# A change to a kernel

A Trainium2 kernel in raw Bass. Each change is traced through the code before it is run; then its result is given, and at the end why.

## The inputs

From the reference program:

~~~python
D_MODEL = 1024
BATCH = 1
SEQ = 1024
DEPTH = 1
ATT_HEADS = 8
ATT_KV_HEADS = 2
ATT_GROUP = ATT_HEADS // ATT_KV_HEADS
ATT_HEAD_DIM = 64
WINDOW = 128
ATT_BLOCK = 128
ROPE_THETA = 500000.0
ROPE_DIM = ATT_HEAD_DIM // 4
DN_HEADS = 4
DN_KEY_DIM = 128
DN_VAL_DIM = 128
DN_CONV = 4
DN_CHUNK = 64
ATT_Q_W = ATT_HEADS * ATT_HEAD_DIM
ATT_KV_W = ATT_KV_HEADS * ATT_HEAD_DIM
DN_QK_W = DN_HEADS * DN_KEY_DIM
DN_V_W = DN_HEADS * DN_VAL_DIM
DN_QKV_W = 2 * DN_QK_W + DN_V_W
MIX_W = ATT_Q_W + DN_V_W
IN_W = ATT_Q_W + 2 * ATT_KV_W + DN_QKV_W + DN_V_W + 2 * DN_HEADS
IN_SPLITS = (ATT_Q_W,
             ATT_Q_W + ATT_KV_W,
             ATT_Q_W + 2 * ATT_KV_W,
             ATT_Q_W + 2 * ATT_KV_W + DN_QKV_W,
             ATT_Q_W + 2 * ATT_KV_W + DN_QKV_W + DN_V_W,
             ATT_Q_W + 2 * ATT_KV_W + DN_QKV_W + DN_V_W + DN_HEADS)
PEER_HEADS = 8
PEER_KEYS = 128
PEER_EXPERTS = PEER_KEYS * PEER_KEYS
PEER_QDIM = 256
PEER_HALF = PEER_QDIM // 2
def setup_inputs(seed: int = 0):
    key = jax.random.key(seed)
    ks = jax.random.split(key, 17)
    f32 = jnp.float32
    def nrm(k, shape, scale):
        return jax.random.normal(k, shape, f32) * scale
    def gain(k, shape):
        return 1.0 + 0.02 * jax.random.normal(k, shape, f32)
    return {
        'x': nrm(ks[0], (BATCH, SEQ, D_MODEL), 1.0),
        'norm1_w': gain(ks[1], (DEPTH, D_MODEL)),
        'w_in': nrm(ks[2], (DEPTH, D_MODEL, IN_W), D_MODEL ** -0.5),
        'att_q_norm': gain(ks[3], (DEPTH, ATT_HEAD_DIM)),
        'att_k_norm': gain(ks[4], (DEPTH, ATT_HEAD_DIM)),
        'att_sinks': nrm(ks[5], (DEPTH, ATT_HEADS), 0.5),
        'dn_conv_w': nrm(ks[6], (DEPTH, DN_CONV, DN_QKV_W), DN_CONV ** -0.5),
        'dn_A_log': jnp.log(jax.random.uniform(ks[7], (DEPTH, DN_HEADS), f32, 1.0, 16.0)),
        'dn_dt_bias': 1.0 + 0.1 * jax.random.normal(ks[8], (DEPTH, DN_HEADS), f32),
        'dn_out_norm': gain(ks[9], (DEPTH, DN_VAL_DIM)),
        'w_out': nrm(ks[10], (DEPTH, MIX_W, D_MODEL), MIX_W ** -0.5),
        'norm2_w': gain(ks[11], (DEPTH, D_MODEL)),
        'peer_w_query': nrm(ks[12], (DEPTH, D_MODEL, PEER_HEADS * PEER_QDIM), D_MODEL ** -0.5),
        'peer_sub_keys1': nrm(ks[13], (DEPTH, PEER_KEYS, PEER_HALF), PEER_HALF ** -0.5),
        'peer_sub_keys2': nrm(ks[14], (DEPTH, PEER_KEYS, PEER_HALF), PEER_HALF ** -0.5),
        'peer_expert_down': nrm(ks[15], (DEPTH, PEER_EXPERTS, D_MODEL), D_MODEL ** -0.5),
        'peer_expert_up': nrm(ks[16], (DEPTH, PEER_EXPERTS, D_MODEL), PEER_HEADS ** -0.5),
    }
def setup_inputs(seed=0):
    import zlib
    import numpy as np
    out = dict(_drawn_inputs(seed))
    spreads = {}
    factors = {'att_q_norm': 6.416,
     'att_k_norm': 6.986,
     'att_sinks': 200.0,
     'dn_dt_bias': 37.891,
     'dn_out_norm': 9.298,
     'dn_A_log': 4.795,
     'norm2_w': 9.699}
    for name, (base, spread) in spreads.items():
        noise = np.random.default_rng([zlib.crc32(name.encode()), seed]).standard_normal(out[name].shape)
        drawn = base * np.exp(spread * noise) if base else spread * noise
        out[name] = jnp.asarray(drawn.astype(out[name].dtype))
    for name, factor in factors.items():
        out[name] = (out[name] * factor).astype(out[name].dtype)
    return out
~~~

## The kernel

This version passes the check below. Parts that the changes do not touch are left out, as marked.

~~~python
from contextlib import ExitStack
import numpy as np
import concourse.bass as bass
from concourse import mybir
F32 = mybir.dt.float32
U32 = mybir.dt.uint32
ALU = mybir.AluOpType
ACT = mybir.ActivationFunctionType
AX = mybir.AxisListType
P = 128
SEQ, D = 1024, 1024
TILES, KT = SEQ // P, D // P
AH, KVH, HD, ROPE = 8, 2, 64, 16
DH, DK, CONV = 4, 128, 4
QK_W = (AH + KVH) * HD
DN0 = QK_W + KVH * HD
GATE0 = DN0 + 3 * DH * DK
BETA0 = GATE0 + DH * DK
# ... lines 19 to 25 stand in the diff
LEVELS = 7
RING = 8
# ... lines 28 to 30 left out
NW = 2
DIAGS = 16
# ... lines 33 to 35 left out
C_ID, C_ONE, C_TRI, C_LEV = 0, P, 2 * P, 3 * P
C_M0 = C_LEV + LEVELS * P
C_M1 = C_M0 + 2 * P
C_IOTA = C_M1 + 2 * P
C_EPS = C_IOTA + TOPK
# ... lines 41 to 57 stand in the diff
        def sem(name):
            return ctx.enter_context(nc.semaphore(name))
        def steps(name, n):
            return Steps(sem(name), n)
        down_ring = sb("down_ring", [P, RING, D])
        up_ring = sb("up_ring", [P, RING, D])
        wring = sb("wring", [P, NW, KT * CH])
# ... lines 65 to 67 left out
        xt = sb("xt", [P, D + ROPE])
        hT = sb("hT", [P, KT, P])
        proj = sb("proj", [P, IN_W])
# ... lines 71 to 73 left out
        bufA = sb("bufA", [P, 2048])
        bufB = sb("bufB", [P, 2048])
        st = sb("st", [P, 96])
        gs = sb("gs", [P, 24, DH])
        cin = sb("cin", [P, 12, CONV - 1 + P])
        ya = sb("ya", [P, 12, P])
        yb = sb("yb", [P, 12, P])
        state = sb("state", [P, DH, P])
        mix = sb("mix", [P, D])
# ... lines 83 to 101 left out
        W = ctx.enter_context(nc.psum_tensor("W", [P, 6, 512], F32))
# ... lines 103 to 106 left out
        eps = cst[:, C_EPS:C_EPS + 1]
        norm1 = col[:, K_N1:K_N1 + KT]
# ... lines 109 to 128 left out
        dec = proj[:, 0:512].rearrange("p (h i) -> p h i", h=DH)
        lm = proj[:, DN0:DN0 + 1024].rearrange("p (n h i) -> p n h i", n=2, h=DH)
        intra = proj[:, DN0 + 1024:DN0 + 1536].rearrange("p (h i) -> p h i", h=DH)
        sabf = mix[:, 0:256].rearrange("p (s m) -> p s m", s=2)
# ... lines 133 to 138 stand in the diff
            return ap.rearrange("p a b -> p (a b)")
        def over_last(ap, n):
            return ap.unsqueeze(2).broadcast_to([P, ap.shape[1], n])
# ... lines 142 to 144 left out
        x_in = sem("x_in")
        w_in = [sem(f"w_in{i}") for i in range(NW)]
        down_in = [sem(f"down_in{i}") for i in range(RING)]
# ... lines 148 to 157 stand in the diff
        GT = steps("gate_step", 21)
        SG = steps("silu_gate", 1)
        CO = steps("core_step", 18)
        LV = steps("level_step", 4 * LEVELS)
        LM = steps("level_mask", LEVELS)
        OU = steps("out_step", 9)
# ... lines 164 to 167 left out
        idx_ready = sem("idx_ready")
        handed = sem("handed")
        handed_late = sem("handed_late")
        down_free = sem("down_free")
        gelu_done = sem("gelu_done")
        wgt_done = sem("wgt_done")
        diag_done = sem("diag_done")
        up_free = sem("up_free")
        out_ready = sem("out_ready")
# ... lines 177 to 245 stand in the diff
            for reg in (tile_no, late_no, down_no, up_no):
                pool.reg_mov(reg, DIAGS - RING if reg is up_no else 0)
            def wait_next(sem_, reg):
                pool.reg_add(reg, reg, 1)
                pool.wait_ge(consts_in, 48)
                pool.wait_ge(sem_, reg)
# ... lines 252 to 261 left out
            def tile(last):
                for k in range(SLOTS):
                    if k + DOT_LEAD < SLOTS or not last:
                        down((k + DOT_LEAD) % SLOTS)
                    if k == HALF:
                        wait_next(handed_late, late_no)
                    wait_next(up_free, up_no)
# ... lines 269 to 273 left out
            tile(True)
        @block.tensor
# ... lines 276 to 308 stand in the diff
                last.then_inc(DN.sem, 1)
                pe.wait_ge(AT.sem, AT.upto(t, 8))
                transposes(bank(0), [flat(qk2[:, 2 * j:2 * j + 2, :]) for j in range(4)])
                pe.transpose(W[:, 1, 0:P], flat(qk2[:, AH:AH + KVH, :]), ident).then_inc(AT.sem, 1)
            def scores_seg(t):
                pe.wait_ge(AT.sem, AT.upto(t, 11))
# ... lines 315 to 321 left out
            def pv_seg(t):
# ... lines 323 to 335 left out
            def qk_norm_seg(t):
# ... lines 337 to 343 left out
            def decay_seg(t):
# ... lines 345 to 349 left out
                pe.matmul(W[:, 1, :], ones, flat(db), start=True, stop=True).then_inc(GT.sem, 1)
            def core_a(t):
                for hh in range(DH):
                    pe.matmul(bank(2)[:, hh, :], ya[:, 4 + hh, :], ya[:, 4 + hh, :], start=True, stop=True)
                for hh in range(DH):
                    last = pe.matmul(bank(3)[:, hh, :], ya[:, 4 + hh, :], ya[:, hh, :], start=True, stop=True)
                last.then_inc(CO.sem, 1)
# ... lines 357 to 363 stand in the diff
                for hh in range(DH):
                    last = pe.matmul(bank(0)[:, hh, :], ya[:, hh, :], state[:, hh, :], start=True, stop=True)
                last.then_inc(CO.sem, 1)
            def level(m):
                def seg(t):
                    pe.wait_ge(LM.sem, LM.upto(t, m + 1))
                    if m:
                        pe.wait_ge(LV.sem, LV.upto(t, 4 * m))
                    else:
                        pe.wait_ge(CO.sem, CO.upto(t, 4))
                    for hh in range(DH):
                        last = pe.matmul(bank(2)[:, hh, :], lm[:, m % 2, hh, :], inv[:, hh, :], start=True, stop=True)
                    last.then_inc(LV.sem, 1)
                    pe.wait_ge(LV.sem, LV.upto(t, 4 * m + 2))
                    for hh in range(DH):
                        last = pe.matmul(bank(4)[:, hh, :], yy[:, hh, :], invT[:, hh, :], start=True, stop=True)
                    if m < LEVELS - 1:
                        for hh in range(DH):
                            last = pe.matmul(bank(3)[:, hh, :], invT[:, hh, :], yy[:, hh, :], start=True, stop=True)
                    last.then_inc(LV.sem, 1)
# ... lines 384 to 395 left out
            def mix_seg(t):
                pe.wait_ge(CO.sem, CO.upto(t, 18))
                transposes(bank(0), [mix[:, P * j:P * j + P] for j in range(4)])
                transposes(bank(1), [mix[:, P * j:P * j + P] for j in range(4, 8)]).then_inc(OU.sem, 1)
# ... lines 400 to 406 stand in the diff
                transposes(bank(0), [h2[:, P * j:P * j + P] for j in range(4)])
                transposes(bank(1), [h2[:, P * j:P * j + P] for j in range(4, 8)]).then_inc(OU.sem, 1)
            def query(c):
# ... lines 410 to 421 stand in the diff
                                         for j in range(4)]).then_inc(QT.sem, 1)
                pe.wait_ge(QT.sem, QT.upto(t, 2 * c + 2))
                for j in range(4):
                    last = pe.matmul(W[:, 2 + c, P * j:P * j + P], bufB[:, CH * c + P * j:CH * c + P * j + P],
                                     keysT[:, j % 2, :], start=True, stop=True)
# ... lines 427 to 444 stand in the diff
                                         start=k == 0, stop=k == SLOTS - 1)
                    last.then_inc(up_free, 1)
            interleaved(pe, segments, slots)
        @block.scalar
        def _(act):
# ... lines 450 to 477 stand in the diff
                for g in range(3):
                    last = act.copy(cin[:, 4 * g:4 * g + 4, CONV - 1:], bank(2 + g))
                last.then_inc(DN.sem, 1)
                act.wait_ge(AT.sem, AT.upto(t, 9))
                act.copy(qT[:, :, :], bank(0)).then_inc(AT.sem, 1)
            def scores_seg(t):
                act.wait_ge(AT.sem, AT.upto(t, 16))
                for hh in range(AH):
                    act.activation(bufA[:, 256 * hh:256 * hh + 256], bufA[:, 256 * hh:256 * hh + 256], ACT.Exp,
                                   bias=st[:, 40 + hh:41 + hh], accum_out=st[:, 56 + hh:57 + hh])
                act.activation(st[:, 64:72], st[:, 48:56], ACT.Exp).then_inc(AT.sem, 1)
            def pv_seg(t):
# ... lines 490 to 493 left out
            def qk_norm_seg(t):
# ... lines 495 to 499 left out
                act.activation(yb[:, 0:8, :], W[:, 2:4, :].rearrange("p b (n i) -> p (b n) i", n=4), ACT.Sqrt,
                               bias=eps).then_inc(DN.sem, 1)
# ... lines 502 to 505 left out
            def decay_seg(t):
# ... lines 507 to 514 left out
            def none(t):
                pass
            def level(m):
                def seg(t):
                    act.wait_ge(LV.sem, LV.upto(t, 4 * m + 1))
                    act.copy(yy[:, :, :], bank(2)).then_inc(LV.sem, 1)
# ... lines 521 to 533 left out
            def norm2_seg(t):
                act.wait_ge(OU.sem, OU.upto(t, 3))
                act.activation(h, x2[:, :], ACT.Square, accum_out=st[:, 80:81]).then_inc(OU.sem, 1)
                act.wait_ge(OU.sem, OU.upto(t, 4))
                act.activation(st[:, 81:82], st[:, 80:81], ACT.Sqrt, bias=eps, scale=1.0 / D).then_inc(OU.sem, 1)
                act.wait_ge(OU.sem, OU.upto(t, 8))
                for g in range(2):
                    last = act.copy(hT[:, 4 * g:4 * g + 4, :], bank(g))
                last.then_inc(OU.sem, 1)
# ... lines 543 to 549 stand in the diff
                return seg
# ... lines 551 to 571 stand in the diff
        @block.vector
# ... lines 573 to 583 stand in the diff
            dve.memset(v2[:, :, :], 0.0).then_inc(cleared, 1)
            dve.memset(cin[:, :, :], 0.0).then_inc(cleared, 1)
# ... lines 586 to 588 left out
            dve.tensor_scalar(gs[:, 22, :], gs[:, 23, :], -1.0, None, ALU.mult).then_inc(negA.sem, 1)
            dve.wait_ge(negA.sem, 2)
            dve.wait_ge(cleared, 4)
            def norm1_seg(t):
                dve.wait_ge(N1.sem, N1.upto(t, 2))
                dve.reciprocal(st[:, 2:3], st[:, 1:2]).then_inc(N1.sem, 1)
                dve.wait_ge(N1.sem, N1.upto(t, 5))
                for g in range(2):
# ... lines 597 to 602 stand in the diff
                dve.wait_ge(AT.sem, AT.upto(t, 1))
                dve.tensor_reduce(st[:, 10:20], h[:, 0:QK_W].rearrange("p (n d) -> p n d", d=HD), AX.X,
                                  ALU.add).then_inc(AT.sem, 1)
                dve.wait_ge(AT.sem, AT.upto(t, 3))
                dve.reciprocal(st[:, 30:40], st[:, 20:30]).then_inc(AT.sem, 1)
                dve.wait_ge(AT.sem, AT.upto(t, 4))
                qk3 = qk.rearrange("p (n d) -> p n d", d=HD)
                dve.tensor_tensor(qk3, proj[:, 0:QK_W].rearrange("p (n d) -> p n d", d=HD),
                                  over_last(st[:, 30:40], HD), ALU.mult).then_inc(AT.sem, 1)
# ... lines 612 to 619 left out
                dve.wait_ge(AT.sem, AT.upto(t, 6))
# ... lines 621 to 625 left out
                last.then_inc(AT.sem, 1)
                dve.wait_ge(AT.sem, AT.upto(t, 7))
                dve.tensor_tensor(x12[:, :, 0, :], rope_c[:, :, 0, :], rope_s[:, :, 1, :], ALU.subtract)
# ... lines 629 to 635 stand in the diff
                dve.wait_ge(MV.sem, MV.upto(t, 1))
                dve.tensor_copy(v2[:, 1, :], proj[:, QK_W:QK_W + P])
# ... lines 638 to 644 stand in the diff
                    last = dve.scalar_tensor_tensor(
                        out=s3[:, 2 * b:2 * b + 2, :], in0=bank(2 + b, 2), scalar=HD ** -0.5,
                        in1=over_mid(cst[:, c0:c0 + 2 * P], 2), op0=ALU.mult, op1=ALU.add)
                last.then_inc(AT.sem, 1)
                dve.wait_ge(AT.sem, AT.upto(t, 13))
                dve.tensor_reduce(st[:, 72:80], s3, AX.X, ALU.max).then_inc(AT.sem, 1)
                dve.wait_ge(AT.sem, AT.upto(t, 14))
                dve.tensor_tensor(st[:, 72:80], st[:, 72:80], sinks, ALU.max).then_inc(AT.sem, 1)
                dve.wait_ge(AT.sem, AT.upto(t, 15))
# ... lines 654 to 659 left out
            def conv_seg(t):
# ... lines 661 to 669 left out
                for i in range(2, CONV + 1):
                    dve.wait_ge(DN.sem, DN.upto(t, 2 * i))
                    dve.tensor_tensor(ya[:, :, :], ya[:, :, :], yb[:, :, :], ALU.add).then_inc(DN.sem, 1)
                    if i < CONV:
                        dve.wait_ge(DN.sem, DN.upto(t, 2 * i + 1))
                        tap(yb, i).then_inc(DN.sem, 1)
                dve.wait_ge(AT.sem, AT.upto(t, 19))
                dve.wait_ge(PT.sem, PT.upto(t, 4))
                dve.tensor_tensor(mix[:, 0:512].rearrange("p (n d) -> p n d", d=HD), bank(0, AH),
                                  over_last(st[:, 72:80], HD), ALU.mult).then_inc(PT.sem, 1)
            def qk_norm_seg(t):
                dve.wait_ge(DN.sem, DN.upto(t, 13))
                dve.reciprocal(yb[:, 0:8, :], yb[:, 0:8, :]).then_inc(DN.sem, 1)
# ... lines 683 to 685 left out
                dve.tensor_tensor(ya[:, 4:8, :], ya[:, 4:8, :], yb[:, 4:8, :], ALU.mult).then_inc(DN.sem, 1)
            def decay_seg(t):
# ... lines 688 to 733 left out
            def core_a(t):
# ... lines 735 to 751 left out
            def level(m):
                def seg(t):
                    if m < LEVELS - 1:
                        masked(t, m + 1).then_inc(LM.sem, 1)
                    dve.wait_ge(LV.sem, LV.upto(t, 4 * m + 3))
                    if m < LEVELS - 1:
                        dve.tensor_tensor(inv, inv, bank(3), ALU.subtract)
                    dve.tensor_tensor(invT, invT, bank(4), ALU.subtract).then_inc(LV.sem, 1)
                return seg
            def core_b(t):
# ... lines 762 to 766 left out
                dve.tensor_tensor(state[:, :, :], state[:, :, :], bank(4), ALU.add).then_inc(CO.sem, 1)
                dve.wait_ge(CO.sem, CO.upto(t, 12))
                dve.tensor_reduce(gs[:, 20, :], o_sq, AX.X, ALU.add).then_inc(CO.sem, 1)
                dve.wait_ge(CO.sem, CO.upto(t, 14))
                dve.reciprocal(gs[:, 20, :], gs[:, 21, :]).then_inc(CO.sem, 1)
                dve.wait_ge(CO.sem, CO.upto(t, 15))
                dve.tensor_tensor(o_dn, o_dn, over_last(gs[:, 20, :], P), ALU.mult).then_inc(CO.sem, 1)
                dve.wait_ge(CO.sem, CO.upto(t, 16))
                dve.tensor_tensor(o_dn, o_dn, over_mid(dn_w, DH), ALU.mult).then_inc(CO.sem, 1)
# ... lines 776 to 782 stand in the diff
                dve.reciprocal(st[:, 82:83], st[:, 81:82]).then_inc(OU.sem, 1)
                dve.wait_ge(OU.sem, OU.upto(t, 6))
                dve.scalar_tensor_tensor(out=h2[:, :], in0=x2[:, :], scalar=st[:, 82:83], in1=norm2,
                                         op0=ALU.mult, op1=ALU.mult).then_inc(OU.sem, 1)
            s_in = flat(W[:, 2:6, :]).rearrange("p (n k) -> p n k", k=NKEY)
            def top(c):
# ... lines 789 to 791 left out
                own = proj[:, 1024:2048].rearrange("p (s m k) -> p s m k", s=2, k=TOPK)
# ... lines 793 to 797 left out
                def seg(t):
                    def after(k):
                        wait_before_max(TK, t, 15 * c + k)
# ... lines 801 to 864 left out
                    dve.scalar_tensor_tensor(out=idx[:, mine], in0=pick[:, 0, mine], scalar=float(NKEY),
                                             in1=pick[:, 1, mine], op0=ALU.mult, op1=ALU.add).then_inc(TK.sem, 1)
                return seg
            def gate_seg(t):
# ... lines 869 to 871 left out
                dve.tensor_reduce(gsum[:, 0, :], gates[:, :, :], AX.X, ALU.add).then_inc(SM.sem, 1)
                dve.wait_ge(SM.sem, SM.upto(t, 3))
                dve.reciprocal(gsum[:, 1, :], gsum[:, 0, :]).then_inc(SM.sem, 1)
# ... lines 875 to 907 stand in the diff
            dve.sem_inc(down_free, RING)
            interleaved(dve, segments, slots, DOT_LEAD, hand, final)
def kernel(x, norm1_w, w_in, att_q_norm, att_k_norm, att_sinks, dn_conv_w, dn_A_log, dn_dt_bias, dn_out_norm,
# ... lines 911 to 920 left out
    consts = np.concatenate(
# ... lines 922 to 924 left out
    def chunks(w):
# ... lines 926 to 931 left out
    arrays = {
# ... lines 933 to 936 left out
        "rows": np.concatenate([np.tile(att_q_norm[0], AH), np.tile(att_k_norm[0], KVH), dn_dt_bias[0], dn_A_log[0],
# ... lines 938 to 943 left out
    nc = bacc.Bacc("TRN2", target_bir_lowering=False, num_devices=1)
    arrays = {n: np.ascontiguousarray(a) for n, a in arrays.items()}
# ... lines 946 to 951 stand in the diff
~~~

## The check

Each version is built for the chip and then run in the instruction-level simulator with its race detector on. The run must end, and the outputs must be finite and agree with the reference within bounds. A version can fail by a data race, a semaphore race, a deadlock, NaN or inf, wrong values, a read of memory that it has not written, or a refusal by the build. The simulator fills memory that was never written with NaN and refuses most reads of bytes that still belong to an earlier tile.

## Change 1, to the kernel above

~~~diff
--- before.py
+++ after.py
@@ -19,7 +19,6 @@
 IN_W = BETA0 + 2 * DH
 CH = 512
 N_IN, N_OUT, N_QRY = -(-IN_W // CH), D // CH, 4
-CHUNKS = N_IN + N_OUT + N_QRY
 PH, NKEY, TOPK = 8, 128, 16
 SLOTS = PH * TOPK
 EPS = 1e-6
@@ -41,17 +40,59 @@
 C_W = C_EPS + 1
 K_N1, K_CONV, K_KEYS = 0, KT, KT + CONV * 12
 K_W = K_KEYS + 2 * NKEY
-SEG_SLOTS = ([4, 2] + [4] * N_IN + [4, 6, 4, 4, 6, 4] + [2] * LEVELS + [4, 4, 2, 4, 4]
-             + [4] * N_QRY + [4, 8, 8, 2])
-assert sum(SEG_SLOTS) == SLOTS and all(n % 2 == 0 for n in SEG_SLOTS)
+OWN, BOTH, LOADED = "own", "both", "loaded"
+SEG_SLOTS = {
+    OWN: [4, 2] + [4] * N_IN + [4, 4, 4, 4, 4, 4] + [4, 2] * 3 + [4] + [4, 2, 2, 4, 4] + [4] * N_QRY + [4, 6, 6, 4],
+    BOTH: [4, 4, 2, 2] + [2, 2] * N_IN + [2, 4, 4, 4, 4, 4] + [2, 4] * 3 + [2] + [4, 2, 4, 4, 4]
+    + [4] * N_QRY + [4, 6, 4, 2],
+    LOADED: [2, 2, 4] + [4, 6, 6, 6, 6, 4] + [4] * LEVELS + [4, 4, 4, 6, 4] + [4] * N_QRY + [4, 8, 6, 4],
+}
+class Place:
+    def __init__(self, r, mul, add):
+        self.r, self.mul, self.add = r, mul, add
+    def times(self, n, k=0):
+        if self.r is None:
+            return self.add * n + k
+        return self.r * (self.mul * n) + (self.add * n + k)
+    def scaled(self, n, k):
+        return Place(self.r, self.mul * n, self.add * n + k)
+    def before(self):
+        return Place(self.r, self.mul, self.add - 1)
+    def after(self):
+        return Place(self.r, self.mul, self.add + 1)
+class Tile:
+    def __init__(self, r, kind):
+        if kind == OWN:
+            first = r == 0
+            self.number = Place(None, 0, 0 if first else TILES - 1)
+            self.round = Place(None, 0, r)
+            self.in_group, self.tail_group = (Place(None, 0, g) for g in ((0, 1) if first else (3 * r - 1, 3 * r)))
+            self.copied = Place(None, 0, 0 if first else 2 * N_IN * r - N_IN)
+        else:
+            r = r if isinstance(r, Place) else Place(r, 1, 0)
+            self.number = r.scaled(2, -1 if kind == BOTH else 0)
+            self.round = r
+            self.in_group = r.scaled(3, -1)
+            self.tail_group = r.scaled(3, 0 if kind == BOTH else 1)
+            self.copied = r.scaled(2 * N_IN, -N_IN)
+        self.first = self.number.r is None and self.number.add == 0
+        self.kind = kind
 class Steps:
     def __init__(self, sem, n):
         self.sem, self.n = sem, n
     def upto(self, t, k):
-        return t * self.n + k
+        return t.number.times(self.n, k)
+class RoundSteps(Steps):
+    def __init__(self, sem, n, first=0):
+        self.sem, self.n, self.first = sem, n, first
+    def upto(self, t, k):
+        return t.round.times(self.n, k - self.first * self.n)
+GROUP = N_IN
+assert GROUP == N_OUT + N_QRY and GROUP % NW == 0 and TILES % 2 == 0
+ROUNDS = TILES // 2
 def chunk_cols(c):
     return min(CH, IN_W - c * CH) if c < N_IN else CH
-def build(nc, x_rope, weights, experts_down, experts_up, rows, cols, consts, out):
+def build(nc, x_rope, weights, experts_down, experts_up, rows, cols, consts, spill, out):
     with ExitStack() as ctx:
         def sb(name, shape, dt=F32):
             return ctx.enter_context(nc.sbuf_tensor(name, shape, dt))
@@ -133,6 +174,10 @@
         pick = mix[:, 256:512].rearrange("p (s m) -> p s m", s=2)
         i16f = mix[:, 512:768].rearrange("p (n k) -> p n k", k=TOPK)
         out_sb = mix
+        xb = bufB[:, 0:D]
+        hb = bufA[:, D:2 * D]
+        hbT = ya[:, 4:12, :]
+        staged = [bufB[:, CH * c:CH * c + CH] for c in range(4)] + [hb[:, CH * c:CH * c + CH] for c in range(2)]
         def bank(b, n=4):
             return W[:, b, :].rearrange("p (n i) -> p n i", n=n)
         def flat(ap):
@@ -148,10 +193,16 @@
         up_in = [sem(f"up_in{i}") for i in range(RING)]
         negA = steps("neg_exp_a", 2)
         cleared = sem("cleared")
-        N1 = steps("norm1_step", 6)
-        MM = steps("chunk_mm", CHUNKS)
+        xb_in = sem("xb_in")
+        spilled = sem("spilled")
+        proj_in = sem("proj_in")
+        N1 = RoundSteps(sem("norm1_step"), 6)
+        NB = RoundSteps(sem("norm1_next"), 6, 1)
+        chunk_used = sem("chunk_used")
+        FP = RoundSteps(sem("first_product"), N_IN, 1)
         MV = steps("window_moved", 1)
-        EV = steps("chunk_out", N_IN + N_QRY)
+        in_copied = sem("in_copied")
+        QC = steps("query_copied", N_QRY)
         AT = steps("att_step", 19)
         PT = steps("probs_t", 5)
         DN = steps("dn_step", 16)
@@ -177,69 +228,106 @@
         stored = sem("stored")
         block = ctx.enter_context(nc.Block())
         PER_RING = 16 * SLOTS // RING
-        PER_W = 16 * CHUNKS // NW
+        PER_GROUP = 16 * GROUP // NW
+        def is_first(t):
+            return t.r is None and t.add == 0
+        def wait_projected(eng, t):
+            if t.kind == LOADED:
+                eng.wait_ge(proj_in, t.round.times(16))
+            else:
+                eng.wait_ge(in_copied, t.copied.times(1, 2 * N_IN if t.kind == BOTH else N_IN))
         def interleaved(eng, segments, slots, lead=0, hand=lambda t: None, final=lambda u, t: None):
-            assert len(segments) == len(SEG_SLOTS)
-            for seg in segments:
-                seg(0)
-            hand(0)
-            slots(0, 0, lead)
-            final(None, 0)
-            with eng.Fori(1, TILES) as t:
-                k = lead
-                for seg, n in zip(segments, SEG_SLOTS):
+            def body(t):
+                u, k = t.number.before(), lead
+                assert len(segments[t.kind]) == len(SEG_SLOTS[t.kind]) and sum(SEG_SLOTS[t.kind]) == SLOTS
+                for seg, n in zip(segments[t.kind], SEG_SLOTS[t.kind]):
                     seg(t)
-                    slots(t - 1, min(k, SLOTS), min(k + n, SLOTS))
+                    slots(u, min(k, SLOTS), min(k + n, SLOTS))
                     k += n
-                hand(t)
-                slots(t, 0, lead)
-                final(t - 1, t)
-            slots(TILES - 1, lead, SLOTS)
-            final(TILES - 1, None)
+                hand(t.number)
+                slots(t.number, 0, lead)
+                final(u, t.number)
+            t0, last = Tile(0, OWN), Tile(ROUNDS, OWN)
+            for seg in segments[OWN]:
+                seg(t0)
+            hand(t0.number)
+            slots(t0.number, 0, lead)
+            final(None, t0.number)
+            with eng.Fori(1, ROUNDS) as r:
+                body(Tile(r, BOTH))
+                body(Tile(r, LOADED))
+            body(last)
+            slots(last.number, lead, SLOTS)
+            final(last.number, None)
         @block.sync
         def _(sp):
             sp.dma_start(cst[:, :], consts).then_inc(consts_in, 16)
             sp.dma_start(row[:, :], rows.broadcast_to([P, R_W])).then_inc(consts_in, 16)
             sp.dma_start(col[:, :], cols).then_inc(consts_in, 16)
             counted = sp.alloc_register("counted")
-            def wait_apart(sem_, t, n, k):
-                if isinstance(t, int):
-                    sp.wait_ge(sem_, t * n + k)
+            def wait_apart(sem_, place, n, k):
+                if place.r is None:
+                    sp.wait_ge(sem_, place.times(n, k))
                     return
-                sp.reg_mul(counted, t, n)
-                sp.reg_add(counted, counted, k)
+                sp.reg_mul(counted, place.r, place.mul * n)
+                sp.reg_add(counted, counted, place.add * n + k)
                 sp.wait_ge(consts_in, 48)
                 sp.wait_ge(sem_, counted)
+            def tokens(place):
+                return slice(place.add * P, place.add * P + P) if place.r is None else bass.ds(place.times(P), P)
+            def load_group(group, first_chunk, chunks, wait=True):
+                for c in chunks:
+                    if wait:
+                        sp.wait_ge(chunk_used, group.times(GROUP, c - NW + 1))
+                    n = chunk_cols(first_chunk + c)
+                    sp.dma_start(wring[:, c % NW, 0:KT * n],
+                                 weights[first_chunk + c, :, 0:KT * n]).then_inc(w_in[c % NW], 16)
             def load_x(t):
-                tok = slice(t * P, t * P + P) if isinstance(t, int) else bass.ds(t * P, P)
-                sp.dma_start(xt[:, :], x_rope[tok, :]).then_inc(x_in, 16)
-            def load_chunks(t, chunks, first=False):
-                for c in chunks:
-                    if not first:
-                        sp.wait_ge(MM.sem, MM.upto(t, c - NW + 1))
-                    n = chunk_cols(c)
-                    sp.dma_start(wring[:, c % NW, 0:KT * n], weights[c, :, 0:KT * n]).then_inc(w_in[c % NW], 16)
-            def next_tile(t):
-                wait_apart(OU.sem, t, OU.n, 3)
-                load_x(t + 1)
-                load_chunks(t + 1, range(NW))
-            def store_before(t):
-                u = t - 1
-                tok = slice(u * P, u * P + P) if isinstance(u, int) else bass.ds(u * P, P)
-                wait_apart(out_ready, t, 1, 0)
-                sp.dma_start(out[tok, :], out_sb[:, :]).then_inc(stored, 16)
-                wait_apart(stored, t, 16, 0)
-            load_x(0)
-            load_chunks(0, range(NW), first=True)
-            load_chunks(0, range(NW, CHUNKS))
-            next_tile(0)
-            with sp.Fori(1, TILES - 1) as t:
-                load_chunks(t, range(NW, CHUNKS))
-                next_tile(t)
-                store_before(t)
-            load_chunks(TILES - 1, range(NW, CHUNKS))
-            store_before(TILES - 1)
-            store_before(TILES)
+                sp.dma_start(xt[:, :], x_rope[tokens(t.number), :]).then_inc(x_in, 16)
+            def ahead(t):
+                wait_apart(OU.sem, t.number.before(), OU.n, 3)
+                load_x(t)
+                if t.kind == LOADED:
+                    load_group(t.tail_group, N_IN, range(NW))
+                    sp.wait_ge(spilled, t.round.times(32))
+                    sp.wait_ge(idx_ready, t.number.times(1))
+                    sp.dma_start(proj[:, :], spill).then_inc(proj_in, 16)
+                else:
+                    load_group(t.in_group, 0, range(NW))
+            def rest(t):
+                if t.kind == BOTH:
+                    wait_apart(idx_ready, t.number, 1, 0)
+                    sp.dma_start(xb, x_rope[tokens(t.number.after()), 0:D]).then_inc(xb_in, 16)
+                if t.kind != LOADED:
+                    load_group(t.in_group, 0, range(NW, N_IN))
+                if t.kind == BOTH:
+                    sp.wait_ge(in_copied, t.copied.times(1, 8))
+                    sp.dma_start(spill[:, 0:4 * CH], bufB[:, :]).then_inc(spilled, 16)
+                    load_group(t.tail_group, N_IN, range(NW))
+                    sp.wait_ge(in_copied, t.copied.times(1, 2 * N_IN))
+                    sp.dma_start(spill[:, 4 * CH:], hb[:, 0:IN_W - 4 * CH]).then_inc(spilled, 16)
+                load_group(t.tail_group, N_IN, range(0 if t.kind == OWN else NW, GROUP))
+            def store_before(place):
+                u = place.before()
+                wait_apart(out_ready, place, 1, 0)
+                sp.dma_start(out[tokens(u), :], out_sb[:, :]).then_inc(stored, 16)
+                wait_apart(stored, place, 16, 0)
+            t0, last = Tile(0, OWN), Tile(ROUNDS, OWN)
+            load_x(t0)
+            load_group(t0.in_group, 0, range(NW), wait=False)
+            rest(t0)
+            ahead(Tile(Place(None, 0, 1), BOTH))
+            with sp.Fori(1, ROUNDS) as r:
+                t, t_next = Tile(r, BOTH), Tile(r, LOADED)
+                rest(t)
+                ahead(t_next)
+                store_before(t.number)
+                rest(t_next)
+                ahead(Tile(Place(r, 1, 1), BOTH))
+                store_before(t_next.number)
+            rest(last)
+            store_before(last.number)
+            store_before(last.number.after())
         @block.gpsimd
         def _(pool):
             tile_no, late_no, down_no, up_no = (pool.alloc_register(n) for n in ("tile_no", "late_no", "down_no", "up_no"))
@@ -276,33 +364,47 @@
         def _(pe):
             pe.wait_ge(consts_in, 48)
             pe.sem_inc(up_free, DIAGS)
-            def chunk(t, c, dst, src):
-                pe.wait_ge(w_in[c % NW], t * PER_W + 16 * (c // NW + 1))
-                n = chunk_cols(c)
+            def chunk(group, first_chunk, c, dst, src, done=chunk_used):
+                pe.wait_ge(w_in[c % NW], group.times(PER_GROUP, 16 * (c // NW + 1)))
+                n = chunk_cols(first_chunk + c)
                 wc = wring[:, c % NW, 0:KT * n].rearrange("p (k n) -> p k n", k=KT)
                 for k in range(KT):
                     last = pe.matmul(dst[:, 0:n], src[:, k, :], wc[:, k, :], start=k == 0, stop=k == KT - 1)
-                last.then_inc(MM.sem, 1)
+                last.then_inc(done, 1)
             def transposes(dst, blocks):
                 for j, b in enumerate(blocks):
                     last = pe.transpose(dst[:, j, :], b, ident)
                 return last
             def norm1_seg(t):
-                if not isinstance(t, int):
-                    pe.wait_ge(idx_ready, t)
+                if not t.first:
+                    pe.wait_ge(idx_ready, t.number.times(1))
                 pe.wait_ge(N1.sem, N1.upto(t, 4))
                 transposes(bank(0), [h[:, P * j:P * j + P] for j in range(4)])
                 transposes(bank(1), [h[:, P * j:P * j + P] for j in range(4, 8)]).then_inc(N1.sem, 1)
+            def norm1_next(t):
+                pe.wait_ge(NB.sem, NB.upto(t, 4))
+                transposes(bank(0), [hb[:, P * j:P * j + P] for j in range(4)])
+                transposes(bank(1), [hb[:, P * j:P * j + P] for j in range(4, 8)]).then_inc(NB.sem, 1)
             def project(c):
                 def seg(t):
+                    n = 2 * c if t.kind == BOTH else c
                     if c == 0:
                         pe.wait_ge(N1.sem, N1.upto(t, 6))
-                    if c >= 4:
-                        pe.wait_ge(EV.sem, EV.upto(t, c - 3))
-                    chunk(t, c, W[:, 2 + c % 4, :], hT)
+                    if n >= 4:
+                        pe.wait_ge(in_copied, t.copied.times(1, n - 3))
+                    chunk(t.in_group, 0, c, W[:, 2 + n % 4, :], hT, FP.sem if t.kind == BOTH else chunk_used)
+                return seg
+            def project_next(c):
+                def seg(t):
+                    n = 2 * c + 1
+                    if c == 0:
+                        pe.wait_ge(NB.sem, NB.upto(t, 6))
+                    if n >= 4:
+                        pe.wait_ge(in_copied, t.copied.times(1, n - 3))
+                    chunk(t.in_group, 0, c, W[:, 2 + n % 4, :], hbT)
                 return seg
             def transpose_seg(t):
-                pe.wait_ge(EV.sem, EV.upto(t, N_IN))
+                wait_projected(pe, t)
                 for g in range(3):
                     last = transposes(bank(2 + g), [proj[:, DN0 + P * b:DN0 + P * b + P]
                                                     for b in range(4 * g, 4 * g + 4)])
@@ -357,7 +459,7 @@
                 pe.wait_ge(DN.sem, DN.upto(t, 16))
                 pe.wait_ge(SG.sem, SG.upto(t, 1))
                 pe.wait_ge(GT.sem, GT.upto(t, 20))
-                if isinstance(t, int):
+                if t.first:
                     pe.wait_ge(cleared, 4)
                 for hh in range(DH):
                     pe.matmul(bank(5)[:, hh, :], ya[:, 4 + hh, :], state[:, hh, :], start=True, stop=True)
@@ -400,7 +502,7 @@
             def project_out(c):
                 def seg(t):
                     pe.wait_ge(OU.sem, OU.upto(t, 2))
-                    chunk(t, N_IN + c, W[:, 2 + c, :], hT)
+                    chunk(t.tail_group, N_IN, c, W[:, 2 + c, :], hT)
                 return seg
             def norm2_seg(t):
                 pe.wait_ge(OU.sem, OU.upto(t, 7))
@@ -410,12 +512,12 @@
                 def seg(t):
                     if c < N_QRY:
                         pe.wait_ge(OU.sem, OU.upto(t, 9))
-                        chunk(t, N_IN + N_OUT + c, W[:, 2 + c, :], hT)
+                        chunk(t.tail_group, N_IN, N_OUT + c, W[:, 2 + c, :], hT)
                     if c > 0:
                         keys(t, c - 1)
                 return seg
             def keys(t, c):
-                pe.wait_ge(EV.sem, EV.upto(t, N_IN + c + 1))
+                pe.wait_ge(QC.sem, QC.upto(t, c + 1))
                 if c >= 2:
                     pe.wait_ge(QT.sem, QT.upto(t, 2 * c - 2))
                 transposes(bank(c % 2), [bufA[:, CH * c + P * j:CH * c + P * j + P]
@@ -427,18 +529,23 @@
                 last.then_inc(SC.sem, 1)
             def none(t):
                 pass
-            segments = [none, norm1_seg] + [project(c) for c in range(N_IN)] + [
-                transpose_seg, scores_seg, pv_seg, qk_norm_seg, decay_seg, core_a] + [
+            tail = [transpose_seg, scores_seg, pv_seg, qk_norm_seg, decay_seg, core_a] + [
                 level(m) for m in range(LEVELS)] + [core_b, mix_seg, project_out(0), project_out(1), norm2_seg] + [
                 query(c) for c in range(N_QRY + 1)] + [none, none, none]
+            segments = {
+                OWN: [none, norm1_seg] + [project(c) for c in range(N_IN)] + tail,
+                BOTH: [none, norm1_seg, project(0), norm1_next, project_next(0), none]
+                + [f(c) for c in range(1, N_IN) for f in (project, project_next)] + tail,
+                LOADED: [none, none, none] + tail,
+            }
             def slots(u, k0, k1):
                 if k0 == k1:
                     return
                 if k0 == 0:
-                    pe.wait_ge(handed_late, u + 1)
+                    pe.wait_ge(handed_late, u.times(1, 1))
                 for k in range(k0, k1):
-                    pe.wait_ge(diag_done, u * SLOTS + k + 1)
-                    pe.wait_ge(up_in[k % RING], u * PER_RING + 16 * (k // RING + 1))
+                    pe.wait_ge(diag_done, u.times(SLOTS, k + 1))
+                    pe.wait_ge(up_in[k % RING], u.times(PER_RING, 16 * (k // RING + 1)))
                     for c in range(2):
                         last = pe.matmul(acc[:, c, :], diag[:, k % DIAGS, :],
                                          up_ring[:, k % RING, CH * c:CH * c + CH],
@@ -450,28 +557,51 @@
             act.wait_ge(consts_in, 48)
             act.activation(gs[:, 23, :], row[:, R_AL:R_AL + DH], ACT.Exp).then_inc(negA.sem, 1)
             def norm1_seg(t):
-                if not isinstance(t, int):
-                    act.wait_ge(idx_ready, t)
-                act.wait_ge(x_in, t * 16 + 16)
+                if not t.first:
+                    act.wait_ge(idx_ready, t.number.times(1))
+                act.wait_ge(x_in, t.number.times(16, 16))
                 act.activation(h, xt[:, 0:D], ACT.Square, accum_out=st[:, 0:1]).then_inc(N1.sem, 1)
                 act.wait_ge(N1.sem, N1.upto(t, 1))
                 act.activation(st[:, 1:2], st[:, 0:1], ACT.Sqrt, bias=eps, scale=1.0 / D).then_inc(N1.sem, 1)
                 act.wait_ge(N1.sem, N1.upto(t, 3))
                 act.activation(h, xt[:, 0:D], ACT.Copy, scale=st[:, 2:3]).then_inc(N1.sem, 1)
-            def copy_chunk(t, c, dst, src):
-                act.wait_ge(MM.sem, MM.upto(t, c + 1))
-                act.copy(dst, src).then_inc(EV.sem, 1)
+            def norm1_next(t):
+                act.wait_ge(xb_in, t.round.times(16))
+                act.activation(hb, xb, ACT.Square, accum_out=st[:, 3:4]).then_inc(NB.sem, 1)
+                act.wait_ge(NB.sem, NB.upto(t, 1))
+                act.activation(st[:, 4:5], st[:, 3:4], ACT.Sqrt, bias=eps, scale=1.0 / D).then_inc(NB.sem, 1)
+                act.wait_ge(NB.sem, NB.upto(t, 3))
+                act.activation(hb, xb, ACT.Copy, scale=st[:, 5:6]).then_inc(NB.sem, 1)
+            def qk_square(t):
+                if t.kind == LOADED:
+                    act.wait_ge(x_in, t.number.times(16, 16))
+                    wait_projected(act, t)
+                else:
+                    act.wait_ge(in_copied, t.copied.times(1, 3 if t.kind == BOTH else 2))
+                act.activation(h[:, 0:QK_W], proj[:, 0:QK_W], ACT.Square).then_inc(AT.sem, 1)
+            def qk_rms(t):
+                act.wait_ge(AT.sem, AT.upto(t, 2))
+                act.activation(st[:, 20:30], st[:, 10:20], ACT.Sqrt, bias=eps,
+                               scale=1.0 / HD).then_inc(AT.sem, 1)
             def project(c):
                 def seg(t):
                     if c == 2:
-                        act.wait_ge(EV.sem, EV.upto(t, 2))
-                        act.activation(h[:, 0:QK_W], proj[:, 0:QK_W], ACT.Square).then_inc(AT.sem, 1)
+                        qk_square(t)
                     if c == 3:
-                        act.wait_ge(AT.sem, AT.upto(t, 2))
-                        act.activation(st[:, 20:30], st[:, 10:20], ACT.Sqrt, bias=eps,
-                                       scale=1.0 / HD).then_inc(AT.sem, 1)
+                        qk_rms(t)
                     n = chunk_cols(c)
-                    copy_chunk(t, c, proj[:, CH * c:CH * c + n], W[:, 2 + c % 4, 0:n])
+                    if t.kind == BOTH:
+                        act.wait_ge(FP.sem, FP.upto(t, c + 1))
+                    else:
+                        act.wait_ge(chunk_used, t.in_group.times(GROUP, c + 1))
+                    bank_no = 2 + (2 * c if t.kind == BOTH else c) % 4
+                    act.copy(proj[:, CH * c:CH * c + n], W[:, bank_no, 0:n]).then_inc(in_copied, 1)
+                return seg
+            def project_next(c):
+                def seg(t):
+                    n = chunk_cols(c)
+                    act.wait_ge(chunk_used, t.in_group.times(GROUP, c + 1))
+                    act.copy(staged[c][:, 0:n], W[:, 2 + (2 * c + 1) % 4, 0:n]).then_inc(in_copied, 1)
                 return seg
             def transpose_seg(t):
                 act.wait_ge(DN.sem, DN.upto(t, 2))
@@ -543,7 +673,8 @@
             def query(c):
                 def seg(t):
                     if c < N_QRY:
-                        copy_chunk(t, N_IN + N_OUT + c, bufA[:, CH * c:CH * c + CH], W[:, 2 + c, :])
+                        act.wait_ge(chunk_used, t.tail_group.times(GROUP, N_OUT + c + 1))
+                        act.copy(bufA[:, CH * c:CH * c + CH], W[:, 2 + c, :]).then_inc(QC.sem, 1)
                     if c > 0:
                         act.wait_ge(QT.sem, QT.upto(t, 2 * c - 1))
                         act.copy(bufB[:, CH * c - CH:CH * c], W[:, (c - 1) % 2, :]).then_inc(QT.sem, 1)
@@ -551,21 +682,26 @@
             def gate_exp(t):
                 act.wait_ge(SM.sem, SM.upto(t, 1))
                 act.activation(gates[:, :, :], gates[:, :, :], ACT.Exp).then_inc(SM.sem, 1)
-            segments = [none, norm1_seg] + [project(c) for c in range(N_IN)] + [
-                transpose_seg, scores_seg, pv_seg, qk_norm_seg, decay_seg, none] + [
+            tail = [transpose_seg, scores_seg, pv_seg, qk_norm_seg, decay_seg, none] + [
                 level(m) for m in range(LEVELS)] + [core_b, mix_seg, none, none, norm2_seg] + [
                 query(c) for c in range(N_QRY + 1)] + [none, gate_exp, none]
+            segments = {
+                OWN: [none, norm1_seg] + [project(c) for c in range(N_IN)] + tail,
+                BOTH: [none, norm1_seg, project(0), norm1_next, project_next(0), none]
+                + [f(c) for c in range(1, N_IN) for f in (project, project_next)] + tail,
+                LOADED: [none, qk_square, qk_rms] + tail,
+            }
             def slots(u, k0, k1):
                 for k in range(k0, k1, 2):
-                    act.wait_ge(down_free, u * SLOTS + RING + k + 2)
+                    act.wait_ge(down_free, u.times(SLOTS, RING + k + 2))
                     act.activation(act_s[:, k:k + 2], dots[:, k:k + 2], ACT.Gelu).then_inc(gelu_done, 1)
-                    act.wait_ge(gelu_done, u * (SLOTS // 2) + k // 2 + 1)
+                    act.wait_ge(gelu_done, u.times(SLOTS // 2, k // 2 + 1))
                     for j in (k, k + 1):
                         act.activation(wgt[:, j:j + 1], act_s[:, j:j + 1], ACT.Copy,
                                        scale=gatesc[:, j:j + 1]).then_inc(wgt_done, 1)
-                    act.wait_ge(wgt_done, u * SLOTS + k + 2)
+                    act.wait_ge(wgt_done, u.times(SLOTS, k + 2))
                     for j in (k, k + 1):
-                        act.wait_ge(up_free, u * SLOTS + j + 1)
+                        act.wait_ge(up_free, u.times(SLOTS, j + 1))
                         act.activation(diag[:, j % DIAGS, :], ident, ACT.Copy,
                                        scale=wgt[:, j:j + 1]).then_inc(diag_done, 1)
             interleaved(act, segments, slots, DIAG_LEAD)
@@ -573,11 +709,11 @@
         def _(dve):
             level_reg = dve.alloc_register("level_reg")
             def wait_before_max(stage, t, k):
-                if isinstance(t, int):
+                if t.number.r is None:
                     dve.wait_ge(stage.sem, stage.upto(t, k))
                     return
-                dve.reg_mul(level_reg, t, stage.n)
-                dve.reg_add(level_reg, level_reg, k)
+                dve.reg_mul(level_reg, t.number.r, t.number.mul * stage.n)
+                dve.reg_add(level_reg, level_reg, t.number.add * stage.n + k)
                 dve.wait_ge(consts_in, 48)
                 dve.wait_ge(stage.sem, level_reg)
             dve.memset(kTw[:, :], 0.0).then_inc(cleared, 1)
@@ -597,6 +733,14 @@
                     last = dve.tensor_tensor(hT[:, 4 * g:4 * g + 4, :], bank(g),
                                              over_last(norm1[:, 4 * g:4 * g + 4], P), ALU.mult)
                 last.then_inc(N1.sem, 1)
+            def norm1_next(t):
+                dve.wait_ge(NB.sem, NB.upto(t, 2))
+                dve.reciprocal(st[:, 5:6], st[:, 4:5]).then_inc(NB.sem, 1)
+                dve.wait_ge(NB.sem, NB.upto(t, 5))
+                for g in range(2):
+                    last = dve.tensor_tensor(hbT[:, 4 * g:4 * g + 4, :], bank(g),
+                                             over_last(norm1[:, 4 * g:4 * g + 4], P), ALU.mult)
+                last.then_inc(NB.sem, 1)
             def none(t):
                 pass
             def qk_seg(t):
@@ -629,7 +773,7 @@
                 dve.tensor_tensor(x12[:, :, 1, :], rope_c[:, :, 1, :], rope_s[:, :, 0, :],
                                   ALU.add).then_inc(AT.sem, 1)
             def transpose_seg(t):
-                dve.wait_ge(EV.sem, EV.upto(t, N_IN))
+                wait_projected(dve, t)
                 dve.tensor_copy(v2[:, 0, :], v2[:, 1, :])
                 dve.tensor_copy(kTw[:, 0:P], kTw[:, P:2 * P]).then_inc(MV.sem, 1)
                 dve.tensor_copy(cin[:, :, 0:CONV - 1], cin[:, :, P:P + CONV - 1]).then_inc(DN.sem, 1)
@@ -638,7 +782,9 @@
                 dve.wait_ge(AT.sem, AT.upto(t, 9))
                 dve.tensor_copy(kTw[:, P:2 * P], W[:, 1, 0:P]).then_inc(AT.sem, 1)
             def softmax_seg(t):
-                c0 = C_M0 if isinstance(t, int) else C_M1
+                c0 = C_M0 if t.first else C_M1
+                if t.kind == BOTH:
+                    dve.wait_ge(spilled, t.round.times(32))
                 s3 = bufA[:, :].rearrange("p (n k) -> p n k", n=AH)
                 dve.wait_ge(AT.sem, AT.upto(t, 12))
                 for b in range(4):
@@ -776,7 +922,7 @@
                 dve.wait_ge(CO.sem, CO.upto(t, 17))
                 dve.tensor_tensor(mix[:, 512:D], flat(o_dn), proj[:, GATE0:BETA0], ALU.mult).then_inc(CO.sem, 1)
             def out_seg(t):
-                dve.wait_ge(MM.sem, MM.upto(t, N_IN + N_OUT))
+                dve.wait_ge(chunk_used, t.tail_group.times(GROUP, N_OUT))
                 dve.tensor_tensor(x2[:, :], xt[:, 0:D], flat(W[:, 2:4, :]), ALU.add).then_inc(OU.sem, 1)
             def norm2_seg(t):
                 dve.wait_ge(OU.sem, OU.upto(t, 5))
@@ -875,33 +1021,37 @@
                 dve.wait_ge(SM.sem, SM.upto(t, 4))
                 dve.tensor_tensor(gates[:, :, :], gates[:, :, :], over_last(gsum[:, 1, :], TOPK),
                                   ALU.mult).then_inc(idx_ready, 1)
-            segments = [none, norm1_seg, none, none, none, qk_seg, none, none,
-                        transpose_seg, softmax_seg, conv_seg, qk_norm_seg, decay_seg, core_a] + [
+            tail = [transpose_seg, softmax_seg, conv_seg, qk_norm_seg, decay_seg, core_a] + [
                 level(m) for m in range(LEVELS)] + [core_b, none, none, out_seg, norm2_seg] + [
                 none, none] + [top(c) for c in range(N_QRY)] + [gate_seg, none]
+            segments = {
+                OWN: [none, norm1_seg, none, none, none, qk_seg, none, none] + tail,
+                BOTH: [none, norm1_seg, none, norm1_next, none, none] + [none] * 4 + [qk_seg] + [none] * 5 + tail,
+                LOADED: [none, none, qk_seg] + tail,
+            }
             def slots(u, k0, k1):
                 for k in range(k0, k1):
-                    dve.wait_ge(down_in[k % RING], u * PER_RING + 16 * (k // RING + 1))
+                    dve.wait_ge(down_in[k % RING], u.times(PER_RING, 16 * (k // RING + 1)))
                     down = down_ring[:, k % RING, :]
                     dve.tensor_tensor_reduce(out=down, in0=down, in1=h2c[:, :], scale=1.0, scalar=0.0,
                                              op0=ALU.mult, op1=ALU.add, accum_out=dots[:, k:k + 1]).then_inc(down_free, 1)
             def hand(t):
-                if not isinstance(t, int):
-                    dve.wait_ge(down_free, t * SLOTS + RING)
-                    dve.wait_ge(wgt_done, t * SLOTS)
-                dve.wait_ge(idx_ready, t + 1)
+                if not is_first(t):
+                    dve.wait_ge(down_free, t.times(SLOTS, RING))
+                    dve.wait_ge(wgt_done, t.times(SLOTS))
+                dve.wait_ge(idx_ready, t.times(1, 1))
                 dve.tensor_copy(idxc[:, :], idx[:, :])
                 dve.tensor_copy(idxu[:, 0:HALF], idx[:, 0:HALF])
                 dve.tensor_copy(gatesc[:, :], flat(gates[:, :, :]))
                 dve.tensor_copy(h2c[:, :], h2[:, :]).then_inc(handed, 1)
-                dve.wait_ge(handed, t + 1)
+                dve.wait_ge(handed, t.times(1, 1))
             def final(u, t):
                 if u is not None:
-                    dve.wait_ge(up_free, u * SLOTS + DIAGS + SLOTS)
+                    dve.wait_ge(up_free, u.times(SLOTS, DIAGS + SLOTS))
                     if t is None:
-                        dve.wait_ge(stored, 16 * u)
+                        dve.wait_ge(stored, u.times(16))
                     dve.tensor_tensor(out_sb[:, :], x2c[:, :], flat(acc[:, :, :]), ALU.add).then_inc(out_ready, 1)
-                    dve.wait_ge(out_ready, u + 1)
+                    dve.wait_ge(out_ready, u.times(1, 1))
                 if t is not None:
                     dve.tensor_copy(idxu[:, HALF:SLOTS], idx[:, HALF:SLOTS])
                     dve.tensor_copy(x2c[:, :], x2[:, :]).then_inc(handed_late, 1)
@@ -946,6 +1096,7 @@
     aps = [nc.dram_tensor(n, a.shape, mybir.dt.from_np(a.dtype), kind="ExternalInput").ap()
            for n, a in arrays.items()]
     out = nc.dram_tensor("out", (SEQ, D), F32, kind="ExternalOutput").ap()
-    build(nc, *aps, out)
+    spill = nc.dram_tensor("spill", (P, IN_W), F32, kind="Internal").ap()
+    build(nc, *aps, spill, out)
     r = run_bass_kernel_spmd(nc, [arrays], core_ids=[0])
     return r.results[0]["out"].reshape(1, SEQ, D)
~~~

### Trace

1. The diff, hunk by hunk.
   - Slot tables per kind (OWN, BOTH, LOADED); `Place`, `Tile`, `RoundSteps`.
   - Views `xb` and the first four slices of `staged` in `bufB`; `hb` and the last two slices of `staged` in `bufA`; `hbT` in `ya[:, 4:12]`.
   - Semaphores `xb_in`, `spilled`, `proj_in`, `NB`, `chunk_used`, `FP`, `in_copied`, `QC` replace `MM` and `EV`.
   - `interleaved` runs tile 0, rounds 1 to 3 of BOTH and LOADED, then tile 7.
   - SP: `load_group`, `ahead`, `rest`, `store_before` in a new order, with a DRAM `spill`.
   - PE: `norm1_next` on banks 0 and 1, `project_next` on banks 3 and 5.
   - ACT: second norm, staged copies, `qk_square`, `qk_rms`.
   - DVE: `norm1_next`, `wait_projected`, the `spilled` wait, `c0` by `t.first`; `hand` and `final` take places.
   - Host: the `spill` tensor.

2. Tables. IN_W = 2824, so N_IN = 6, and GROUP = 6 = 2 + 4. OWN sums to 30+24+18+4+16+16+20 = 128 over 34 segments. BOTH sums to 12+24+22+18+2+18+16+16 = 128 over 42. LOADED sums to 8+32+28+22+16+22 = 128 over 29. The lists are 8+26, 16+26 and 3+26 long. The assertion holds.

3. Numbering. Round 1 gives tiles 1 and 2, round 3 gives 5 and 6, and the last is 7. Weight groups: tile 0 uses 0, 1; round 1 uses 2, 3, 4; round 3 uses 8, 9, 10; tile 7 uses 11, 12. `copied` starts at 6, 18, 30 and 42. Each BOTH makes 12 copies: 6+12 = 18. Counts agree.

4. Can the weight ring be overwritten early? The load of chunk c waits for `group.times(GROUP, c - NW + 1)`. For group 3, chunk 0, that is 17: group 2's chunk 4 is used. In BOTH the first product increments `FP` and only the second increments `chunk_used`, so the slot is released after both. PER_GROUP = 48, and PE waits for 16, 32, 48 within a group. Closed.

5. PSUM banks in BOTH. Products n = 0..11 use bank 2 + n % 4. From n = 4, PE waits for `in_copied` at copied + n - 3, the copy of product n - 4. n = 4 in round 1 waits for 7, which is n = 0's copy. Banks 0 and 1: PE waits `N1` 6 in `project(0)` before `norm1_next` writes them, and `NB` 6 before the next product. Closed.

6. Staging. `xb` is loaded after `idx_ready` reaches tile 2r-1's number, so the previous query work is done. `staged[0]` overwrites `xb`, but its product depends on `NB` 6, which follows ACT's last read of `xb`. Part one of the spill waits for copied + 8, exactly the copies n = 1, 3, 5, 7 into `bufB`. Part two writes 776 columns = 512 + 264, all filled at copied + 12. `softmax_seg` waits for `spilled` at 32r before writing `bufA`. The placement of `qk` and the rope temporaries is in left-out lines.

7. Reload of `proj`. SP waits for `spilled` 32r and `idx_ready` 2r, then loads. ACT, PE and DVE wait for `proj_in` 16r in tile 2r. The next round's spill waits for `in_copied` increments that ACT issues after its `proj_in` wait, so the DRAM buffer is not overwritten while being read. Closed on the printed lines.

8. `mix` doubles as `out_sb`. At the end of the body for tile 2r-1, `final` writes `out_sb` and increments `out_ready`. SP then runs `sp.dma_start(out[tokens(u), :], out_sb[:, :]).then_inc(stored, 16)`. What keeps the next tile from writing `mix` while this DMA reads it? `final` waits for `stored` only `if t is None`, at the very end.

9. Before the change, SP waited for `stored` after each store and only then issued `load_chunks` for chunks 2 onward of the next tile. Those included projection chunks 2 to 5. DVE's `transpose_seg` waited for all projection copies, so `conv_seg` came after the store. The ordering rested on SP's program order.

10. Round 1, new order on SP: `rest(t)`, `ahead(t_next)`, `store_before(t.number)`, `rest(t_next)`. `ahead` for tile 2 issues x, tail chunks 0 and 1, and the `proj` load, all before the store of tile 0's output. After the store, of tile 2's loads only those of `rest(t_next)` follow, with tail group 4, chunks 2 to 5, which serve the queries.

11. DVE in tile 2: `transpose_seg` waits for `proj_in` 16, incremented by a DMA issued before the store. `softmax_seg` has no SP wait for LOADED. `conv_seg` waits for `AT` 19 and `PT` 4, then writes `mix[:, 0:512]`. Those steps trace back to `x_in`, `proj_in` and work on PE, ACT and DVE. None needs chunk 2 of group 4. `project_out(0)` and `(1)` use chunks 0 and 1 and come after `mix` anyway.

12. Could a left-out line wait for `stored`? It is a plain `sem`, not a `Steps`, so a per-tile wait would need arithmetic on `t`. In the segments `t` is now a `Tile`, and such a raw use had to change, for instance to `t.number.times`. A left-out line is unchanged and can reach `t` only through `upto`. No such wait can be hidden in `conv_seg`. The Trainium skill's DMA page says the completion semaphore is the ordering an author has for a transfer; here, before the very end, only SP observes it.

13. Do BOTH tiles share the fault? `store_before(t_next.number)` precedes the next `rest`, whose chunks 2 to 5 feed the projection. They are ordered, as is tile 7. Only tiles 2, 4 and 6 have the open pair: DMA read of `mix`, DVE write of `mix[:, 0:512]`.

14. Weighing. Numbering, ring, banks and spill all close on the printed lines. The missing edge between the store and `conv_seg` of a LOADED tile exists on every schedule. Timing may usually keep the values right, since the DMA is short beside attention, but nothing orders the accesses. The race detector is expected to report it at tile 2, before any wrong value.

Verdict before the run: it fails with a data race (chance of passing: 6 in 100).

### Result

The version failed with a data race.

~~~text
RaceCondition: Single-core race (core 0)
WRITE(mix) without proper synchronization with prior op READ(mix) that updates stored to 16, but this WRITE only waited on stored >= 0. The prior op is SDMA packets on HWDGE queue of SP (qSPDynamicHW) engines 0,1,2,3,4,5,6,7,8,9,10,11,12,13,14,15 (#36 on engine 0).
Prior Instruction I-180 :  SP DMACopy out=[dt.float32@out_set:R[SP_tmp_178][[1024, 128], [1, 1024]], R64[SP_bcreg1_lo:SP_bcreg1_hi]] in=[dt.float32@mix_set:[[1024, 128], [1, 1024]], R64[SP_bcreg1_lo:SP_bcreg1_hi]] queue=qSPDynamicHW mode=Copy oob_is_err=True cce_op=AluOpType.bypass single_packet=False ant_dge_precooked=True  update:S[stored]+=16
Current Instruction I-13466 : DVE TensorTensor wait:S[probs_t]>=R[DVE_tmp_13463] out=[dt.float32@mix_set:[[1024, 128], [1, 512]]] in=[dt.float32@W_set:[[3072, 128], [1, 512]], dt.float32@st_set+72:[[96, 128], [1, 8], [0, 64]]] op=AluOpType.mult  update:S[probs_t]++1
~~~

## Why change 1 failed

Another version passed the same check. Against the failing version:

~~~diff
--- before.py
+++ after.py
@@ -69,7 +69,6 @@
             self.in_group, self.tail_group = (Place(None, 0, g) for g in ((0, 1) if first else (3 * r - 1, 3 * r)))
             self.copied = Place(None, 0, 0 if first else 2 * N_IN * r - N_IN)
         else:
-            r = r if isinstance(r, Place) else Place(r, 1, 0)
             self.number = r.scaled(2, -1 if kind == BOTH else 0)
             self.round = r
             self.in_group = r.scaled(3, -1)
@@ -253,7 +252,8 @@
             hand(t0.number)
             slots(t0.number, 0, lead)
             final(None, t0.number)
-            with eng.Fori(1, ROUNDS) as r:
+            with eng.Fori(0, ROUNDS - 1) as pair:
+                r = Place(pair, 1, 1)
                 body(Tile(r, BOTH))
                 body(Tile(r, LOADED))
             body(last)
@@ -317,13 +317,14 @@
             load_group(t0.in_group, 0, range(NW), wait=False)
             rest(t0)
             ahead(Tile(Place(None, 0, 1), BOTH))
-            with sp.Fori(1, ROUNDS) as r:
+            with sp.Fori(0, ROUNDS - 1) as pair:
+                r = Place(pair, 1, 1)
                 t, t_next = Tile(r, BOTH), Tile(r, LOADED)
                 rest(t)
                 ahead(t_next)
                 store_before(t.number)
                 rest(t_next)
-                ahead(Tile(Place(r, 1, 1), BOTH))
+                ahead(Tile(r.after(), BOTH))
                 store_before(t_next.number)
             rest(last)
             store_before(last.number)
@@ -819,6 +820,8 @@
                     if i < CONV:
                         dve.wait_ge(DN.sem, DN.upto(t, 2 * i + 1))
                         tap(yb, i).then_inc(DN.sem, 1)
+                if t.kind == LOADED:
+                    dve.wait_ge(stored, t.number.before().times(16))
                 dve.wait_ge(AT.sem, AT.upto(t, 19))
                 dve.wait_ge(PT.sem, PT.upto(t, 4))
                 dve.tensor_tensor(mix[:, 0:512].rearrange("p (n d) -> p n d", d=HD), bank(0, AH),
~~~

The message names the pair. The read is SP's `sp.dma_start(out[tokens(u), :], out_sb[:, :])`, the first store, which brings `stored` to 16; `out_sb` is `mix`. The write is DVE's `tensor_tensor` into `mix[:, 0:512]` in `conv_seg`. The first store carries tile 0's output and is issued in round 1 by `store_before(t.number)`, so the write is likely tile 2's.

In the old order SP waited for `stored` and only then loaded the next tile's projection chunks 2 to 5. `transpose_seg` needed all six copies, so `conv_seg` came after the store.

A LOADED tile projects nothing. Its x, its tail chunks 0 and 1 and `proj` are issued in `ahead(t_next)`, before the store. Nothing that DVE waits on before that tile's `conv_seg` follows from the completion of this store; in tile 2 no earlier store exists either, hence "only waited on stored >= 0".

The fourth hunk adds `dve.wait_ge(stored, t.number.before().times(16))` for LOADED: 16, 48 and 80 in tiles 2, 4 and 6, exactly the totals after those stores. That is a real edge and cures the race. The deciding rule, from the Trainium skill's DMA page, is that a DMA is known to be finished once its full completion count has arrived; here DVE had waited for nothing that follows from it before the write. A chip is exposed too: the store could send overwritten bytes. Whether timing hides this is not run.

The trace in hindsight. Steps 8 to 11 decided it: the store of `out_sb`, the old protection through SP's program order, and its loss in LOADED tiles. The message gives the same pair and the same missing wait. Recounted and holding: the three sums of 128, the thresholds 17 and 7, the 776 columns, and the open tiles 2, 4 and 6.

Step 12 rested on left-out lines. Its "can reach `t` only through `upto`" is too broad: the unchanged call `wait_before_max(TK, t, 15 * c + k)` passes `t` to a helper. A wait with a constant was not excluded either. The message settles that doubt, since the write had waited only for `stored >= 0`.

Steps 6 and 7 leave the placement of `qk` and the rope temporaries unseen. Step 14's "Timing may usually keep the values right" is not run.

To carry over. When a change removes or moves work from a DMA queue whose program order stood between a store's completion wait and the next tile's loads, look for every buffer being stored whose next writer was held back only by those loads, in each kind of tile separately.
